# A change to a kernel

A Trainium2 kernel in raw Bass. Each change is traced through the code before it is run; then its result is given, and at the end why.

## The inputs

From the reference program:

~~~python
D_MODEL = 1024
BATCH = 1
SEQ = 256
DEPTH = 2
N_HEADS = 8
N_KV_HEADS = 2
HEAD_DIM = 64
GQA_GROUP = N_HEADS // N_KV_HEADS
WINDOW = 128
ATTN_BLOCK = WINDOW
Q_DIM = N_HEADS * HEAD_DIM
KV_DIM = N_KV_HEADS * HEAD_DIM
N_BUCKETS = 32
MAX_DISTANCE = 128
POOL_WINDOWS = (2, 4, 8, 16)
POOL_GROUPS = 4
POOL_GROUP_DIM = 128
POOL_DIM = POOL_GROUPS * POOL_GROUP_DIM
GMLP_CHUNK = 128
GMLP_GROUPS = 4
GMLP_DIM = 512
GMLP_GROUP_DIM = GMLP_DIM // GMLP_GROUPS
N_BRANCHES = 3
GATE_DIM = N_BRANCHES * D_MODEL
SPLIT_POINTS = (Q_DIM, Q_DIM + KV_DIM, Q_DIM + 2 * KV_DIM, Q_DIM + 2 * KV_DIM + POOL_DIM, Q_DIM + 2 * KV_DIM + POOL_DIM + GMLP_DIM, Q_DIM + 2 * KV_DIM + POOL_DIM + 2 * GMLP_DIM)
IN_DIM = Q_DIM + 2 * KV_DIM + POOL_DIM + 2 * GMLP_DIM + GATE_DIM
PEER_HEADS = 8
N_KEYS = 128
N_EXPERTS = N_KEYS * N_KEYS
PEER_TOPK = 16
PEER_QDIM = 256
PEER_HALF = PEER_QDIM // 2
PEER_BLOCK = 128
EPS = 1e-6
NEG_INF = -1e30
kernel_name = "hybrid_gated_swa_pool_gmlp_peer"
def setup_inputs(seed: int = 0) -> dict:
    key = jax.random.key(seed)
    ks = jax.random.split(key, 24)
    f32 = jnp.float32
    L, D = DEPTH, D_MODEL
    def nrm(k, shape, scale):
        return jax.random.normal(k, shape, f32) * scale
    return {
        "x": nrm(ks[0], (BATCH, SEQ, D), 1.0),
        "rel_bias": nrm(ks[1], (N_BUCKETS, N_HEADS), 0.5),
        "final_gain": 1.0 + nrm(ks[2], (D,), 0.02),
        "attn_norm_gain": 1.0 + nrm(ks[3], (L, D), 0.02),
        "w_in": nrm(ks[4], (L, D, IN_DIM), D ** -0.5),
        "b_gate": nrm(ks[5], (L, GATE_DIM), 0.02),
        "attn_sinks": nrm(ks[6], (L, N_HEADS), 0.5),
        "w_pool": nrm(ks[7], (L, POOL_GROUPS, POOL_GROUP_DIM, POOL_GROUP_DIM), POOL_GROUP_DIM ** -0.5),
        "pool_scale": 1.0 + nrm(ks[8], (L, POOL_DIM), 0.02),
        "gmlp_v_gain": 1.0 + nrm(ks[9], (L, GMLP_DIM), 0.02),
        "w_spatial": nrm(ks[10], (L, GMLP_GROUPS, GMLP_CHUNK, GMLP_CHUNK), GMLP_CHUNK ** -0.5),
        "b_spatial": 1.0 + nrm(ks[11], (L, GMLP_GROUPS, GMLP_CHUNK), 0.02),
        "w_branch_a": nrm(ks[12], (L, Q_DIM, D), Q_DIM ** -0.5),
        "w_branch_b": nrm(ks[13], (L, POOL_DIM, D), POOL_DIM ** -0.5),
        "w_branch_c": nrm(ks[14], (L, GMLP_DIM, D), GMLP_DIM ** -0.5),
        "w_out": nrm(ks[15], (L, D, D), D ** -0.5),
        "ffn_norm_gain": 1.0 + nrm(ks[16], (L, D), 0.02),
        "peer_w_query": nrm(ks[17], (L, D, PEER_HEADS * PEER_QDIM), D ** -0.5),
        "peer_sub_keys1": nrm(ks[18], (L, N_KEYS, PEER_HALF), PEER_HALF ** -0.5),
        "peer_sub_keys2": nrm(ks[19], (L, N_KEYS, PEER_HALF), PEER_HALF ** -0.5),
        "peer_expert_u": nrm(ks[20], (L, N_EXPERTS, D), D ** -0.5),
        "peer_expert_v": nrm(ks[21], (L, N_EXPERTS, D), PEER_HEADS ** -0.5),
    }
def setup_inputs(seed=0):
    import zlib
    import numpy as np
    out = dict(_drawn_inputs(seed))
    spreads = {}
    factors = {'final_gain': 2.777,
     'b_gate': 2.976,
     'attn_sinks': 4.851,
     'gmlp_v_gain': 3.179,
     'b_spatial': 2.674}
    for name, (base, spread) in spreads.items():
        noise = np.random.default_rng([zlib.crc32(name.encode()), seed]).standard_normal(out[name].shape)
        drawn = base * np.exp(spread * noise) if base else spread * noise
        out[name] = __import__('jax').numpy.asarray(drawn.astype(out[name].dtype))
    for name, factor in factors.items():
        out[name] = (out[name] * factor).astype(out[name].dtype)
    return out
~~~

## The kernel

This version passes the check below. Parts that the changes do not touch are left out, as marked.

~~~python
from contextlib import ExitStack
import numpy as np
import concourse.bass as bass
from concourse import mybir
F32 = mybir.dt.float32
F32R = mybir.dt.float32r
U32 = mybir.dt.uint32
ALU = mybir.AluOpType
ACT = mybir.ActivationFunctionType
AX = mybir.AxisListType
P = 128
D = 1024
KD = D // P
S = 256
TT = S // P
DEPTH = 2
HEADS, HD = 8, 64
QC = HEADS * HD // P
WINDOW = 128
BUCKETS, MAX_DIST = 32, 128
# ... lines 21 to 24 left out
PH, TOPK, NK = 8, 16, 128
HALF_N = 512
EPS = 1e-6
NEG = -1e30
# ... lines 29 to 36 stand in the diff
T_V = T_K + 1
T_PZ = T_V + 1
T_GU = T_PZ + GROUPS
T_GV = T_GU + GROUPS
T_MIX = T_GV + 4
MIX_HALF = BR * 6
T_WO = T_MIX + 2 * MIX_HALF
# ... lines 44 to 50 stand in the diff
T_HU = T_PU + PARKED
T_TU = T_HU + HELD
T_PV = T_TU + TAIL
T_MU = T_PV + EARLY
# ... lines 55 to 68 stand in the diff
C_WSP = C_WPOOL + GROUPS * P
C_AGAIN = C_WSP + GROUPS * P
C_FGAIN = C_AGAIN + KD
C_BGATE = C_FGAIN + KD
C_PSCALE = C_BGATE + BR * KD
# ... lines 74 to 78 left out
K_ID = 0
K_IOTA = K_ID + P
# ... lines 81 to 84 left out
K_END = K_OH + NDIST
PLAN = (
    [("h1T", "V")] * 4 + [("q", "A")] * 2 + [("kv", "A")] + [("lg0", "V")] * 2 + [("lg1", "V")] * 4
# ... lines 88 to 94 stand in the diff
NBANK = 8
NGV = sum(who == "V" for _, who in PLAN)
NGA = NG - NGV
# ... lines 98 to 110 left out
def program(nc, x_in, stream, consts_in, rel_in, fgain_in, out):
    ctx = ExitStack()
    with ctx:
        def sb(name, shape, dt=F32):
            return ctx.enter_context(nc.sbuf_tensor(name, shape, dt))
        def sem(name):
            return ctx.enter_context(nc.semaphore(name))
        area_base = -(-nc.sbuf_base // 32) * 32
        area = sb("area", [P, S * NK])
# ... lines 120 to 126 stand in the diff
        coef = sb("coef", [P, 2, 2, S], F32R)
# ... lines 128 to 133 stand in the diff
            a = used[0] if at is None else at
            if at is None:
                used[0] += n
# ... lines 137 to 147 left out
        gates_t = area[:, :].rearrange("p (e t) -> p e t", t=S)
# ... lines 149 to 182 left out
        row = part(TT, PH, 2, NK)
# ... lines 184 to 188 left out
        ca = part(TT, PH, TOPK, dt=U32)
        cb = part(TT, PH, TOPK, dt=U32)
        eq = part(PH, TOPK, TOPK)
# ... lines 192 to 211 stand in the diff
        ident = ids[:, K_ID:K_ID + P]
        iota = ids[:, K_IOTA:K_IOTA + P]
        cinv = maps[:, 0:GROUPS * S].rearrange("p (g t) -> p g t", g=GROUPS)
        tril = maps[:, GROUPS * S:]
        loaded = [sem(f"loaded{i}") for i in range(RING)]
        tiles_used = sem("tiles_used")
        x_loaded = sem("x_loaded")
# ... lines 219 to 229 left out
        lo_pool = sem("lo_pool")
        lo_vector = sem("lo_vector")
# ... lines 232 to 239 left out
        groups_done = sem("groups_done")
        taken_v = sem("taken_v")
        taken_a = sem("taken_a")
# ... lines 243 to 248 left out
        vhat_ready = sem("vhat_ready")
        gm_ready = sem("gm_ready")
        merged_ready = sem("merged_ready")
# ... lines 252 to 257 stand in the diff
        act_done = sem("act_done")
        held_stored = [sem(f"held_stored{i}") for i in range(2)]
        held_loaded = [sem(f"held_loaded{i}") for i in range(2)]
        product_ready = sem("product_ready")
        coef_hi = sem("coef_hi")
        coef_ready = sem("coef_ready")
        x_ready = sem("x_ready")
        fgain_loaded = sem("fgain_loaded")
# ... lines 266 to 272 stand in the diff
            sp.dma_start(x[:, :, :], x_in.rearrange("b (t p) d -> p (b t) d", p=P)).then_inc(x_loaded, 16)
            sp.dma_start(ids[:, :], consts_in[:, 0:2 * P]).then_inc(consts_loaded, 16)
            sp.dma_start(oh, consts_in[0:BUCKETS + 1, K_OH:K_END]).then_inc(rel_loaded, 16)
            sp.dma_start(relx[0:BUCKETS, :], rel_in).then_inc(rel_loaded, 16)
            def load(n, s, l):
                sp.dma_start(ring[:, s, :], stream[bass.ds(l * NT + n, 1)].rearrange("a p c -> (a p) c"))\
# ... lines 279 to 285 stand in the diff
                    load(s, s, l)
                sp.wait_ge(params_ready, l + 1)
                sp.dma_start(maps, consts_in[:, K_CINV:K_OH]).then_inc(maps_loaded, 16)
                for s in range(RING):
                    sp.wait_ge(lo_pool, l * LOP + (s + 2))
                    load(RING + s, s, l)
                sp.wait_ge(rel_written, 16)
                sp.dma_start(bias, bass.AP(scratch.tensor, P - 1, [[NDIST - 1, P], [P * NDIST, HEADS], [1, 2 * P]]))\
                    .then_inc(bias_loaded, 16)
                with sp.Fori(2, T_PU // RING + 1) as r:
                    for s in range(RING):
                        sp.wait_ge(lo_pool, l * LOP + r * RING + (s - RING + 2))
                        load(r * RING + s, s, l)
                def store(b, k):
                    sp.wait_ge(act_done, l * NK + b + 1)
                    sp.dma_start(held[bass.ds(b, 1)].rearrange("a p t -> (a p) t"), act[:, k, :])\
                        .then_inc(held_stored[k], 16)
                def load_behind(r, s):
                    sp.wait_ge(lo_pool, l * LOP + r * RING + (T_PU + s + 2))
# ... lines 305 to 309 left out
                with sp.Fori(1, PARKED // RING) as r:
                    for s in range(RING):
                        load_behind(r, s)
# ... lines 313 to 325 stand in the diff
                        reload(r * RING + s, s % 2)
                with sp.Fori(0, EARLY // RING - 1) as r:
                    for s in range(RING):
                        load_v(r, s, True)
                for s in range(RING):
# ... lines 331 to 346 stand in the diff
            for t in range(TT):
                sp.wait_ge(out_ready, t + 1)
                sp.dma_start(out.rearrange("b (t p) d -> p (b t) d", p=P)[:, t, :], x[:, t, :]).then_inc(out_written, 16)
            sp.wait_ge(out_written, 16 * TT)
        @block.gpsimd
        def _(pool):
            pool.memset(relx[BUCKETS:BUCKETS + 1, :], NEG).then_inc(rel_low, 1)
            pool.sem_inc(lo_pool, 1)
            pool.wait_ge(rel_low, 1)
            pool.wait_ge(rel_loaded, 32)
            pool.tensor_copy(relw.rearrange("p (h r) -> p h r", h=HEADS),
                             relx.unsqueeze(2).to_broadcast([BUCKETS + 1, HEADS, P // HEADS])).then_inc(rel_wide, 1)
            pool.wait_ge(rel_vector, 1)
            pool.wait_ge(loaded[RING - 1], 16)
            pool.dma_start(scratch.rearrange("h (r i) d -> (h r) i d", i=HEADS),
                           relv.unsqueeze(1).to_broadcast([P, HEADS, NDIST])).then_inc(rel_written, 16)
            pool.wait_ge(consts_loaded, 16)
            def subtract(s):
                pool.tensor_tensor(halves[:, s, 1, :], ring[:, s, :], halves[:, s, 0, :].bitcast(F32), ALU.subtract)\
                    .then_inc(lo_pool, 1)
# ... lines 367 to 373 stand in the diff
                low(3, 3, l)
                pool.wait_ge(maps_loaded, l * 16 + 16)
# ... lines 376 to 382 stand in the diff
                with pool.Fori(0, (MAIN - 1) // 2) as r:
                    low(r * 4 + (T_MU + 1), 1, l)
                    low(r * 4 + (T_MU + 3), 3, l)
                low(NT - 3, 1, l)
        @block.scalar
        def _(a):
            eps = stat[:, 15:16]
            one = stat[:, 12:13]
            def roots(base, wait):
                def squares(i):
                    wait(i)
                    hf, t = divmod(i, TT)
# ... lines 395 to 401 left out
                a.activation(stat[:, 0:2], stat[:, 0:2], ACT.Identity, bias=eps, scale=1.0 / D).then_inc(scal, 1)
                squares(3)
                a.wait_ge(scal, base + 5)
                for t in range(TT):
# ... lines 406 to 414 stand in the diff
                    a.wait_ge(loaded[s], l * (16 * NT // RING) + (n - s) * (16 // RING) + 16)
                    a.activation(halves[:, s, 0, :], ring[:, s, :], ACT.Copy).then_inc(hi_done, 1)
                def high_up_to(last):
                    while next_tile[0] <= last:
                        n = next_tile[0]
                        if n >= RING:
                            a.wait_ge(tiles_used, l * NT + (n - RING + 1))
                        high(n, n % RING)
                        next_tile[0] += 1
                def group(name):
                    while PLAN[g[0]][1] != "A":
                        g[0] += 1
                    assert PLAN[g[0]][0] == name, (PLAN[g[0]], name)
                    a.wait_ge(groups_done, l * NG + (g[0] + 1))
                    g[0] += 1
                    return bank[bank_of(g[0] - 1)]
# ... lines 431 to 436 left out
                roots(l * NSCAL, lambda i: a.wait_ge(x_ready, l * 4 + (i + 1)))
                for n in range(2):
                    a.wait_ge(loaded[n], l * (16 * NT // RING) + 16)
                    a.activation(par[:, n * TILE:(n + 1) * TILE], ring[:, n, :], ACT.Copy).then_inc(scal, 1)
                a.wait_ge(scal, l * NSCAL + 7)
                a.sem_inc(params_ready, 1)
# ... lines 443 to 477 left out
                for n in range(2):
                    b = group("pT0")
                    a.activation(pT0[:, 4 * n:4 * n + 4, :], b[:, :].rearrange("p (c t) -> p c t", c=4), ACT.Copy)\
                        .then_inc(taken_a, 1)
                for n in range(4):
                    b = group("pT1")
                    a.activation(pT1[:, 4 * n:4 * n + 4, :], b[:, :].rearrange("p (c t) -> p c t", c=4), ACT.Copy)\
                        .then_inc(taken_a, 1)
                for c in range(QC):
                    b = group("attn")
                    a.activation(attnT[0:HD, c, :], b[0:HD, 0:S], ACT.Copy)
                    a.activation(attnT[HD:P, c, :], b[HD:P, S:], ACT.Copy).then_inc(taken_a, 1)
                for hf in range(2):
                    for br in range(BR):
                        if 3 * hf + br >= 2:
                            a.wait_ge(taken_v, l * NGV + taken_before(first("gate") + 4 * (3 * hf + br - 1))[0])
                        for n in range(2):
                            high_up_to(T_MIX + 6 * (3 * hf + br) + 2 * n + 1 + 3)
                            b = group("gate")
                            for c in range(2):
                                col = C_BGATE + br * KD + hf * 4 + 2 * n + c
                                i = a.activation(sig[:, (3 * hf + br) % 2, 2 * n + c, :], b[:, c * S:(c + 1) * S],
                                                 ACT.Sigmoid, bias=par[:, col:col + 1])
# ... lines 501 to 506 stand in the diff
                    b = group("qq")
                    a.activation(qqT[:, h], b[:, :].rearrange("p (c t) -> p c t", c=2), ACT.Copy).then_inc(taken_a, 1)
                for n in range(8):
                    b = group("score")
                    a.activation(row[:, n // 4, 2 * (n % 4):2 * (n % 4) + 2].rearrange("p h c k -> p (h c k)"),
                                 b[:, :], ACT.Copy).then_inc(taken_a, 1)
                def gelu(k):
                    a.activation(act[:, k, :], bank_u[k][:, 0:S], ACT.Gelu_apprx_tanh).then_inc(act_done, 1)
                def park(r, s):
                    a.wait_ge(tiles_used, l * NT + r * RING + (T_PU + s + 1))
                    a.wait_ge(held_stored[s % 2], l * (8 * (EARLY - 2)) + r * (8 * RING) + 16 * (s // 2 + 1))
# ... lines 518 to 520 left out
                def turn(r, s):
                    a.wait_ge(tiles_used, l * NT + r * RING + (T_PU + s + 1))
# ... lines 523 to 528 left out
                a.activation(sel[:, 2], sel[:, 2], ACT.Exp).then_inc(gexp_ready, 1)
                a.activation(stat[:, 13:14], one, ACT.Gelu_apprx_tanh)
                with a.Fori(EXP_AT, PARKED // RING - 1) as r:
                    for s in range(RING):
# ... lines 533 to 562 stand in the diff
                        high(r * RING + (T_PV + RING + s), s)
                def main(p, s, block=None, last=False):
                    a.wait_ge(tiles_used, l * NT + p + (T_MU + 1))
                    if not last:
                        high(p + (T_MU + RING), s)
                    if block is not None:
                        k = 1 if s == 1 else 0
                        a.wait_ge(coef_ready, l * NK + block - 1)
# ... lines 571 to 582 left out
            roots(NSCAL * DEPTH, lambda i: a.wait_ge(x_ready, 4 * DEPTH + (i + 1)))
        @block.vector
        def _(v):
            v.memset(stat[:, 12:13], 1.0)
            v.memset(stat[:, 15:16], EPS).then_inc(chain, 1)
            v.sem_inc(lo_vector, 1)
            v.wait_ge(x_loaded, 16)
# ... lines 590 to 596 stand in the diff
                    ins.then_inc(chain, 1)
                    v.wait_ge(chain, l * NCHAIN + links[0])
                g = [0]
                def group(name):
                    while PLAN[g[0]][1] != "V":
                        g[0] += 1
                    assert PLAN[g[0]][0] == name, (PLAN[g[0]], name)
                    v.wait_ge(groups_done, l * NG + (g[0] + 1))
                    g[0] += 1
                    return bank[bank_of(g[0] - 1)]
# ... lines 607 to 609 left out
                def transposed(name, col):
                    for n in range(2):
# ... lines 612 to 617 left out
                        for t in range(TT):
                            v.wait_ge(hi_rows, l * 8 + (0 if name == "h1T" else 4) + 2 * n + t + 1)
                            hi, lo = (hT[:, c, 4 * n:4 * n + 4, t * P:(t + 1) * P] for c in range(2))
# ... lines 621 to 698 left out
                for hf in range(2):
                    for br in range(BR):
                        for n in range(2):
# ... lines 702 to 705 left out
                            v.wait_ge(taken_a, l * NGA + taken_before(g[0])[1])
                            if br == 0:
                                v.tensor_tensor(m, s, y, ALU.mult).then_inc(taken_v, 1)
# ... lines 709 to 717 left out
                for hf in range(2):
                    for t in range(TT):
                        b = group("wo")
                        xs = x[:, t, hf * HALF_N:(hf + 1) * HALF_N]
                        v.tensor_tensor(xs, xs, b[:, :], ALU.add).then_inc(taken_v, 1)
                rstd(3, 2, 4)
                diagonals()
                transposed("h2T", C_FGAIN)
                def then_search(ins):
                    links[0] += 1
# ... lines 728 to 734 stand in the diff
                    for t, h, c in rows:
                        i = v.max(val[:, t, h, c, 8 * k:8 * k + 8], row[:, t, h, c, :])
                    then_search(i)
                    for t, h, c in rows:
                        i = v.max_index(idx[:, t, h, c, 8 * k:8 * k + 8], val[:, t, h, c, 8 * k:8 * k + 8], row[:, t, h, c, :])
# ... lines 740 to 773 left out
                for c, rank in ((0, caf), (1, cbf)):
                    for t in range(TT):
# ... lines 776 to 780 left out
                        link(v.tensor_reduce(sel[:, c, t].rearrange("p (h j) -> p h j", h=PH), eq, AX.X, ALU.add))
                v.wait_ge(gexp_ready, l + 1)
                gs = small[:, 0:16].rearrange("p (t h) -> p t h", t=TT)
                link(v.tensor_reduce(gs, gate, AX.X, ALU.add))
                link(v.reciprocal(gs, gs))
# ... lines 786 to 812 stand in the diff
                        v.wait_ge(held_loaded[k], l * (8 * (EARLY - 2)) + (b - k) * 8)
                    else:
                        v.wait_ge(act_done, l * NK + (b if block is None else block) + 1)
                    full = act[:, k, :]
                    v.tensor_tensor(full, full, gates_t[:, bass.ds(b if block is None else block, 1), :].rearrange("p e t -> p (e t)"),
                                    ALU.mult).then_inc(product_ready, 1)
                    v.wait_ge(product_ready, l * NK + b + 1)
                    v.wait_ge(tiles_used, l * NT + used_at)
                    v.tensor_copy(coef[:, k, 0, :], full).then_inc(coef_hi, 1)
# ... lines 822 to 828 stand in the diff
                    for s in range(RING):
                        b = r * RING + s
                        gated(b, s % 2, b + T_PV, s, b + (T_PV - 1), block=r * RING + (s - 2))
                gated(EARLY, 0, T_MU + 2, 2, T_MU - 1)
                gated(EARLY + 1, 1, T_MU + 4, 0, T_MU)
                with v.Fori(1, MAIN // 2 - 1) as r:
                    for k in range(2):
# ... lines 836 to 845 stand in the diff
            v.reciprocal(stat[:, 4:6], stat[:, 2:4]).then_inc(rstd_ready, 1)
            v.wait_ge(fgain_loaded, 16)
            v.wait_ge(rstd_ready, 3 * DEPTH + 1)
            for t in range(TT):
                v.scalar_tensor_tensor(x[:, t, :], x[:, t, :], stat[:, 4 + t:5 + t], ring[:, 0, :], ALU.mult, ALU.mult)\
# ... lines 851 to 863 stand in the diff
                    prev = last_in_bank(g[0])
                    if prev is not None:
                        tv, ta = taken_before(prev + 1)
                        if PLAN[prev][1] == "V":
                            pe.wait_ge(taken_v, l * NGV + tv)
                        else:
                            pe.wait_ge(taken_a, l * NGA + ta)
                    g[0] += 1
                    return bank[bank_of(g[0] - 1)]
                def tile(n, k):
                    pe.wait_ge(lo_pool, l * LOP + n + 2)
# ... lines 875 to 880 left out
                def columns(n, o, second=None):
                    w = tile(n, KD)
                    for k in range(KD):
# ... lines 884 to 886 left out
                        if k == 0:
                            one.then_inc(tiles_used, 1)
# ... lines 889 to 910 left out
                for t in range(TT):
                    for k in range(KD):
                        rows = [hT[:, c, k, t * P:(t + 1) * P] for c in range(2)]
# ... lines 914 to 918 left out
                for blk, per in ((0, 4), (1, 2)):
                    width = (blk + 1) * P
                    for n in range(HEADS // per):
                        b = group(f"lg{blk}")
                        for u in range(per):
                            h = per * n + u
                            rows = slice(0, HD) if h < 4 else slice(HD, P)
# ... lines 926 to 935 left out
                for c in range(2):
                    for kh in range(2):
                        w = tile(T_GV + 2 * c + kh, 4)
                        for t in range(TT):
                            for k in range(4):
                                rows = [hT[:, e, 4 * kh + k, t * P:(t + 1) * P] for e in range(2)]
# ... lines 942 to 988 left out
                for hf in range(2):
                    for br, mixed in enumerate(mixed_h):
                        t0 = T_MIX + hf * MIX_HALF + br * 6
                        for n in range(2):
# ... lines 993 to 995 left out
                            i.then_inc(groups_done, 1)
                        if hf == 0:
                            pe.wait_ge(mixed_ready, l * BR + br + 1)
                        for n in range(2):
                            b = group("branch")
                            w = tile(t0 + 4 + n, 4)
                            for c in range(2):
                                for k in range(4):
# ... lines 1004 to 1006 left out
                                    if c == 0 and k == 0:
                                        one.then_inc(tiles_used, 1)
                            i.then_inc(groups_done, 1)
                b = [[group("wo") for _ in range(TT)] for _ in range(2)]
                for n, (hf, kq) in enumerate(WO_ORDER):
                    w = tile(T_WO + n, 2)
                    pe.wait_ge(merged_ready, l * 4 + kq + 1)
                    for t in range(TT):
                        for k in range(2):
                            rows = [merged_h[:, e, 2 * kq + k, t * P:(t + 1) * P] for e in range(2)]
                            one, i = product(b[hf][t][:, :], rows, (w[:, 0, k], w[:, 1, k]), kq == 0 and k == 0,
                                             kq == 3 and k == 1)
                            if t == 0 and k == 0:
                                one.then_inc(tiles_used, 1)
# ... lines 1021 to 1030 stand in the diff
                for h in range(PH):
                    b = group("qq")
                    for c in range(2):
                        i = columns(T_WQ + 2 * h + c, b[:, c * S:(c + 1) * S], l * 4 + 4 if h + c == 0 else None)
                    i.then_inc(groups_done, 1)
                pe.wait_ge(taken_a, l * NGA + taken_before(first("score"))[1])
                for n in range(8):
# ... lines 1038 to 1043 left out
                    i.then_inc(groups_done, 1)
                def u_product(s, k, opens=False, chunks=range(KD)):
                    w = halves[:, s].rearrange("p h (k c) -> p h k c", k=KD)
                    for c in chunks:
                        one, i = product(bank_u[k][:, 0:S], (w[:, 0, c], w[:, 1, c]), (hT[:, 0, c], hT[:, 1, c]), c == 0,
                                         c == KD - 1)
                        if opens and c == 0:
# ... lines 1051 to 1067 stand in the diff
                        pe.wait_ge(act_done, l * NK + (s - 1))
                    u_product(s, s % 2, opens=s == 0)
                def parked(r, s):
                    pe.wait_ge(lo_pool, l * LOP + r * RING + (T_PU + s + 2))
                    pe.wait_ge(act_done, l * NK + r * RING + (s - 1))
                    u_product(s, s % 2)
                with pe.Fori(1, PARKED // RING - 1) as r:
                    for s in range(RING):
                        parked(r, s)
                for s in range(RING):
# ... lines 1078 to 1114 stand in the diff
                with pe.Fori(0, MAIN // 2 - 1) as r:
                    u_main(r * 2 + (EARLY + 1), 1, 1)
                    v_product(r * 2 + EARLY, 2, 0)
                    u_main(r * 2 + (EARLY + 2), 3, 0)
                    v_product(r * 2 + (EARLY + 1), 0, 1)
# ... lines 1120 to 1140 left out
def lay_out(inp):
# ... lines 1142 to 1147 left out
    for l in range(DEPTH):
# ... lines 1149 to 1169 left out
        for hf in range(2):
# ... lines 1171 to 1175 left out
        wo = inp["w_out"][l].reshape(4, 2, P, 2, HALF_N).transpose(3, 0, 2, 1, 4).reshape(2, 4, P, TILE)
# ... lines 1177 to 1208 left out
~~~

## The check

Each version is built for the chip and then run in the instruction-level simulator with its race detector on. The run must end, and the outputs must be finite and agree with the reference within bounds. A version can fail by a data race, a semaphore race, a deadlock, NaN or inf, wrong values, a read of memory that it has not written, or a refusal by the build. The simulator fills memory that was never written with NaN and refuses most reads of bytes that still belong to an earlier tile.

## Change 1, to the kernel above

~~~diff
--- before.py
+++ after.py
@@ -29,8 +29,8 @@
 LOW = -3e38
 TILE = 1024
 RING = 4
-STEPS = 4
-BODY = 32
+FOUR = 4
+SETS = S // FOUR
 T_PARAM = 0
 T_Q = T_PARAM + 2
 T_K = T_Q + QC
@@ -44,7 +44,7 @@
 T_WQ = T_WO + 8
 T_PU = T_WQ + 2 * PH
 PARKED = 44
-HELD = 48
+HELD = 64
 TAIL = 4
 BESIDE = HELD + TAIL
 EARLY = PARKED + BESIDE
@@ -55,14 +55,12 @@
 NT = T_PU + 2 * NK
 assert T_PU % RING == 0 and PARKED % RING == 0 and HELD % RING == 0 and NK % RING == 0 and TAIL == RING == 4
 MAIN = NK - EARLY
-CHUNKS = 3
 EXP_AT = 8
 SEL_AT = 2
-PER = BODY * CHUNKS // KD
-assert PER * (S // 2 // BODY) == HELD and PER % RING == 0
+assert SETS == HELD
 HIS = NT - 2
-LOP = T_HU + MAIN
-LOV = BESIDE + NK
+LOP = T_PV + MAIN
+LOV = NK
 TERMS = ((0, 0), (0, 1), (1, 0))
 C_SK = 0
 C_WPOOL = C_SK + 2 * NK
@@ -88,7 +86,7 @@
     + [("pz", "V")] * 2 + [("gu", "A")] * 2 + [("gv", "A")] * 2 + [("pT0", "A")] * 2 + [("pT1", "A")] * 4
     + [("attn", "A")] * 4 + [("gmlp", "V")] * 2 + [("pool", "V")] * 2
     + ([("gate", "A")] * 2 + [("branch", "V")] * 2) * (2 * BR)
-    + [("wo", "V")] * 4 + [("h2T", "V")] * 4 + [("qq", "A")] * 8 + [("score", "A")] * 8 + [("sel", "A")] * 2
+    + [("wo", "V")] * 4 + [("h2T", "V")] * 4 + [("qq", "A")] * 8 + [("score", "A")] * 8
 )
 WO_ORDER = [(hf, 2 * half + kq) for half in range(2) for hf in range(2) for kq in range(2)]
 NG = len(PLAN)
@@ -120,7 +118,9 @@
         assert nc.sbuf_base == area_base + 4 * S * NK
         ring = sb("ring", [P, RING, TILE])
         halves = sb("halves", [P, RING, 2, TILE], F32R)
+        x_base = -(-nc.sbuf_base // 32) * 32
         x = sb("x", [P, TT, D])
+        assert nc.sbuf_base == x_base + 4 * TT * D
         hT = sb("hT", [P, 2, KD, S], F32R)
         act = sb("act", [P, 2, S])
         coef_base = -(-nc.sbuf_base // 32) * 32
@@ -128,6 +128,7 @@
         assert nc.sbuf_base == coef_base + 4 * 2 * 2 * S
         ids = sb("ids", [P, 2 * P])
         stat = sb("stat", [P, 16])
+        weight = sb("weight", [P, SETS, 2])
         used = [0]
         def part(*shape, dt=F32, at=None):
             n = int(np.prod(shape))
@@ -192,20 +193,23 @@
         sel = part(3, TT, P)
         used[0] = max(used[0], used_mix)
         assert used[0] <= S * NK, used[0]
-        x_row = x[:, :, :].rearrange("p t d -> p (t d)")
-        selT = x_row[:, 0:3 * S].rearrange("p (c t) -> p c t", c=3)
-        onehot1 = x_row[:, 3 * S:7 * S].rearrange("p (s u k) -> p s u k", s=STEPS, u=2)
-        onehot2 = nc.alloc_sbuf_tensor_at("onehot2", [P, STEPS, 2, NK], F32, offset=coef_base)
+        x_home = nc.dram_tensor("x_home", (P, TT, D), F32).ap()
+        onehot1 = coef[:, :, :, :].rearrange("p k a t -> p (k a t)").rearrange("p (b u k) -> p b u k", b=2, u=FOUR)
+        onehot2 = nc.alloc_sbuf_tensor_at("onehot2", [P, 2, FOUR, 2, NK], F32R, offset=x_base)
+        weight_hi = onehot2[:, 1, 0].rearrange("p h k -> p (h k)")
+        relw_home = nc.alloc_sbuf_tensor_at("rel_rows", [P, NK], F32, offset=coef_base)
         bank = [ctx.enter_context(nc.psum_tensor(f"bank{i}", [P, HALF_N], F32)) for i in range(NBANK)]
         acc = bank[0:4]
-        bank_g = bank[4:6]
         bank_u = bank[6:8]
+        bank_g = bank[2:6]
+        key1T, key2T = (bank[0][:, c * S:(c + 1) * S] for c in range(2))
+        weightT, weight_low = (bank[1][:, c * S:(c + 1) * S] for c in range(2))
         idf = bank[4][:, :].rearrange("p (t h c r) -> p t h c r", t=TT, h=PH, c=2)
         caf, cbf = (bank[5][:, c * S:(c + 1) * S].rearrange("p (t h r) -> p t h r", t=TT, h=PH) for c in range(2))
         act_row = act[:, :, :].rearrange("p s t -> p (s t)")
         relv = act_row[:, 0:NDIST]
         relx = act_row[0:BUCKETS + 1, NDIST:NDIST + HEADS]
-        relw = onehot2[0:BUCKETS + 1, 0, 0, :]
+        relw = relw_home[0:BUCKETS + 1, :]
         oh = area[0:BUCKETS + 1, S * NK - NDIST:S * NK]
         scratch = nc.dram_tensor("rel_scratch", (HEADS, P, NDIST), F32).ap()
         held = nc.dram_tensor("held_blocks", (EARLY, P, S), F32).ap()
@@ -252,6 +256,14 @@
         shifted_ready = sem("shifted_ready")
         gexp_ready = sem("gexp_ready")
         sel_ready = sem("sel_ready")
+        x_saved = sem("x_saved")
+        sel_turned = sem("sel_turned")
+        weights_hi = sem("weights_hi")
+        weights_low = sem("weights_low")
+        mask_ready = sem("mask_ready")
+        low_ready = sem("low_ready")
+        low_placed = sem("low_placed")
+        side_copied = sem("side_copied")
         onehots_ready = sem("onehots_ready")
         outer_done = sem("outer_done")
         table_ready = sem("table_ready")
@@ -266,7 +278,6 @@
         out_ready = sem("out_ready")
         out_written = sem("out_written")
         NQ = S // 2
-        NG4 = S // 4
         block = ctx.enter_context(nc.Block())
         @block.sync
         def _(sp):
@@ -279,7 +290,7 @@
                     .then_inc(loaded[s], 16)
             for k in range(2):
                 sp.sem_inc(held_stored[k], 16)
-            with sp.Fori(0, DEPTH) as l:
+            for l in range(DEPTH):
                 sp.wait_ge(lo_pool, l * LOP + 1)
                 sp.wait_ge(lo_vector, l * LOV + 1)
                 for s in range(RING):
@@ -313,13 +324,13 @@
                         store(r * RING + (s - 2), s % 2)
                 with sp.Fori(0, BESIDE // RING) as r:
                     for s in range(RING):
-                        sp.wait_ge(lo_vector, l * LOV + r * RING + (s + 2))
+                        sp.wait_ge(lo_pool, l * LOP + r * RING + (T_HU + s + 2))
                         load(r * RING + (T_HU + RING + s), s, l)
                         store(r * RING + (PARKED + s - 2), s % 2)
                 def reload(b, k):
                     sp.dma_start(act[:, k, :], held[bass.ds(b, 1)].rearrange("a p t -> (a p) t")).then_inc(held_loaded[k], 16)
                 def load_v(r, s, more):
-                    sp.wait_ge(lo_vector, l * LOV + r * RING + (BESIDE + s + 2))
+                    sp.wait_ge(lo_vector, l * LOV + r * RING + (s + 2))
                     load(r * RING + (T_PV + RING + s), s, l)
                     if more:
                         sp.wait_ge(coef_ready, l * NK + r * RING + (s + 1))
@@ -331,16 +342,18 @@
                     load_v(EARLY // RING - 1, s, s < 2)
                 for s in range(RING):
                     if s in (0, 1, 3):
-                        sp.wait_ge(lo_pool, l * LOP + (T_HU + 1 + (1, 2, 0, 3)[s]))
+                        sp.wait_ge(lo_pool, l * LOP + (T_PV + 1 + (1, 2, 0, 3)[s]))
                     else:
-                        sp.wait_ge(lo_vector, l * LOV + (BESIDE + EARLY + 2))
+                        sp.wait_ge(lo_vector, l * LOV + (EARLY + 2))
                     load(T_MU + RING + s, s, l)
+                sp.wait_ge(outer_done, (l + 1) * NQ)
+                sp.dma_start(x[:, :, :], x_home).then_inc(x_loaded, 16)
                 with sp.Fori(2, 2 * MAIN // RING) as r:
                     for s in range(RING):
                         if s % 2:
-                            sp.wait_ge(lo_pool, l * LOP + r * 2 + (T_HU + 1 + (s - 1) // 2))
+                            sp.wait_ge(lo_pool, l * LOP + r * 2 + (T_PV + 1 + (s - 1) // 2))
                         else:
-                            sp.wait_ge(lo_vector, l * LOV + r * 2 + (BESIDE + EARLY - 1 + s // 2))
+                            sp.wait_ge(lo_vector, l * LOV + r * 2 + (EARLY - 1 + s // 2))
                         load(r * RING + (T_MU + s), s, l)
             sp.wait_ge(x_ready, 4 * DEPTH + 4)
             sp.dma_start(ring[:, 0, :], fgain_in).then_inc(fgain_loaded, 16)
@@ -367,7 +380,7 @@
             def low(n, s, l):
                 pool.wait_ge(hi_done, l * HIS + n - 1)
                 subtract(s)
-            with pool.Fori(0, DEPTH) as l:
+            for l in range(DEPTH):
                 pool.wait_ge(params_ready, l + 1)
                 pool.sem_inc(lo_pool, 2)
                 low(2, 2, l)
@@ -376,7 +389,7 @@
                 for g in range(GROUPS):
                     i = pool.tensor_tensor(wsp[:, g, :], par[:, C_WSP + g * P:C_WSP + (g + 1) * P], tril, ALU.mult)
                 i.then_inc(wsp_ready, 1)
-                with pool.Fori(1, T_HU // RING) as r:
+                with pool.Fori(1, T_PV // RING) as r:
                     for s in range(RING):
                         low(r * RING + s, s, l)
                 low(T_MU, 0, l)
@@ -406,9 +419,8 @@
                     i = a.activation(stat[:, 2 + t:3 + t], stat[:, 6 + t:7 + t], ACT.Sqrt, bias=stat[:, t:t + 1],
                                      scale=1.0 / D)
                 i.then_inc(root_ready, 1)
-            a.sem_inc(table_ready, 2)
             a.wait_ge(chain, 1)
-            with a.Fori(0, DEPTH) as l:
+            for l in range(DEPTH):
                 g = [0]
                 next_tile = [2]
                 def high(n, s):
@@ -501,6 +513,7 @@
                             i.then_inc(taken_a, 1)
                 high_up_to(T_WO + 7 + 3)
                 roots(l * NSCAL + 9, lambda i: a.wait_ge(taken_v, l * NGV + taken_before(first("wo") + i + 1)[0]))
+                a.dma_start(x_home, x[:, :, :]).then_inc(x_saved, 16)
                 high_rows("h2T")
                 for h in range(PH):
                     high_up_to(T_WQ + 2 * h + 1 + 3)
@@ -533,30 +546,40 @@
                         turn(r, s)
                 for s in range(RING):
                     if s == SEL_AT:
-                        for t in range(TT):
-                            b = group("sel")
-                            a.activation(selT[:, :, t * P:(t + 1) * P], b[:, 0:3 * P].rearrange("p (c t) -> p c t", c=3),
-                                         ACT.Copy).then_inc(taken_a, 1)
+                        a.wait_ge(sel_turned, l + 1)
+                        a.wait_ge(x_saved, l * 16 + 16)
+                        a.activation(weight[:, :, :], weightT.rearrange("p (n u) -> p n u", u=FOUR)[:, :, 2:], ACT.Copy)
+                        a.activation(weight_hi, weightT, ACT.Copy).then_inc(weights_hi, 1)
                     turn(PARKED // RING - 1, s)
-                def hold(n, i):
-                    a.wait_ge(tiles_used, l * NT + n + (T_HU + i + 1))
-                    high(n + (T_HU + RING + i), i % RING)
-                    a.wait_ge(held_stored[i % 2], l * (8 * (EARLY - 2)) + n * 8 + (8 * PARKED + 16 * (i // 2 + 1)))
+                def hold(i):
+                    a.wait_ge(tiles_used, l * NT + (T_HU + i + 1))
+                    high(T_HU + RING + i, i % RING)
+                    a.wait_ge(held_stored[i % 2], l * (8 * (EARLY - 2)) + (8 * PARKED + 16 * (i // 2 + 1)))
                     gelu(i % 2)
-                with a.Fori(0, NQ // BODY) as j:
-                    def table(g4):
-                        a.wait_ge(outer_done, l * NQ + j * BODY + (STEPS + 2 * (g4 + 1)))
-                        a.activation(gates_t[:, :, bass.ds(j * (2 * BODY) + 4 * g4, 4)],
-                                     bank_g[g4 % 2][:, :].rearrange("p (t e) -> p e t", t=4), ACT.Copy)\
-                            .then_inc(table_ready, 1)
-                    for q in range(BODY):
-                        if q % 2:
-                            table(q // 2)
-                        for c in range(CHUNKS * q, CHUNKS * (q + 1)):
-                            if c % KD == KD - 1:
-                                hold(j * PER, c // KD)
+                def weighted(n):
+                    a.wait_ge(low_placed, l * SETS + n + 1)
+                    for u in range(2, FOUR):
+                        rows = onehot2[:, n % 2, u, 0, :]
+                        i = a.activation(rows, rows.bitcast(F32), ACT.Copy, scale=weight[:, n, u - 2:u - 1])
+                    i.then_inc(onehots_ready, 1)
+                def side(q):
+                    a.wait_ge(outer_done, l * NQ + q + 1)
+                    a.activation(gates_t[:, :, 2 * q:2 * q + 2],
+                                 bank_g[q % 4][:, :].rearrange("p (t h e) -> p h e t", t=2, h=2)[:, 0], ACT.Copy)\
+                        .then_inc(side_copied, 1)
+                a.wait_ge(weights_hi, l + 1)
+                weighted(0)
+                for n in range(SETS):
+                    if n >= 1:
+                        side(2 * n - 2)
+                        side(2 * n - 1)
+                    if n + 1 < SETS:
+                        weighted(n + 1)
+                    hold(n)
+                side(NQ - 2)
+                side(NQ - 1)
                 for i in range(TAIL):
-                    hold(HELD, i)
+                    hold(HELD + i)
                 with a.Fori(0, EARLY // RING) as r:
                     for s in range(RING):
                         a.wait_ge(tiles_used, l * NT + r * RING + (T_PV + s + 1))
@@ -590,7 +613,7 @@
             v.sem_inc(x_ready, 4)
             v.wait_ge(rel_product, 1)
             v.tensor_copy(relv, bank[0][:, 0:NDIST]).then_inc(rel_vector, 1)
-            with v.Fori(0, DEPTH) as l:
+            for l in range(DEPTH):
                 links = [1]
                 def link(ins):
                     links[0] += 1
@@ -728,7 +751,7 @@
                     ins.then_inc(chain, 1)
                     v.wait_ge(chain, l * NCHAIN + links[0])
                     v.memset(stat[:, 14:15], 0.0)
-                v.wait_ge(taken_a, l * NGA + NGA - 2)
+                v.wait_ge(taken_a, l * NGA + NGA)
                 v.memset(stat[:, 14:15], 0.0)
                 rows = [(t, h, c) for t in range(TT) for h in range(PH) for c in range(2)]
                 for k in range(2):
@@ -786,27 +809,48 @@
                 for t in range(TT):
                     i = v.tensor_tensor(gate[:, t], gate[:, t], gs[:, t].unsqueeze(2).to_broadcast([P, PH, TOPK]), ALU.mult)
                 i.then_inc(sel_ready, 1)
+                v.wait_ge(sel_turned, l + 1)
+                v.wait_ge(x_saved, l * 16 + 16)
+                v.wait_ge(weights_hi, l + 1)
+                v.tensor_tensor(weight_low, weightT, weight_hi.bitcast(F32), ALU.subtract).then_inc(weights_low, 1)
+                v.wait_ge(weights_low, l + 1)
+                def add_side(q):
+                    v.wait_ge(side_copied, l * NQ + q + 1)
+                    g2 = gates_t[:, :, 2 * q:2 * q + 2]
+                    v.tensor_tensor(g2, g2, bank_g[q % 4][:, :].rearrange("p (t h e) -> p h e t", t=2, h=2)[:, 1], ALU.add)\
+                        .then_inc(table_ready, 1)
+                def onehots(n, between=None):
+                    if n >= 2:
+                        v.wait_ge(outer_done, l * NQ + 2 * (n - 1))
+                    ts = slice(n * FOUR, (n + 1) * FOUR)
+                    keys1, keys2, low_weights = (c[:, ts].unsqueeze(2).to_broadcast([P, FOUR, NK])
+                                                 for c in (key1T, key2T, weight_low))
+                    numbers = iota.unsqueeze(1).to_broadcast([P, FOUR, NK])
+                    hi, lo = (onehot2[:, n % 2, :, c, :] for c in range(2))
+                    v.tensor_tensor(hi, keys2, numbers, ALU.is_equal).then_inc(mask_ready, 1)
+                    if between is not None:
+                        add_side(between)
+                    v.wait_ge(mask_ready, l * SETS + n + 1)
+                    v.tensor_tensor(lo, hi.bitcast(F32), low_weights, ALU.mult).then_inc(low_ready, 1)
+                    v.tensor_tensor(onehot1[:, n % 2], keys1, numbers, ALU.is_equal)
+                    v.wait_ge(low_ready, l * SETS + n + 1)
+                    v.tensor_tensor(hi[:, 0:2], hi[:, 0:2].bitcast(F32),
+                                    weightT[:, n * FOUR:n * FOUR + 2].unsqueeze(2).to_broadcast([P, 2, NK]), ALU.mult)\
+                        .then_inc(low_placed, 1)
+                onehots(0)
+                onehots(1)
+                for n in range(1, SETS):
+                    if n + 1 < SETS:
+                        onehots(n + 1, 2 * n - 2)
+                    else:
+                        add_side(2 * n - 2)
+                    add_side(2 * n - 1)
+                add_side(NQ - 2)
+                add_side(NQ - 1)
                 def low(n, s):
                     v.wait_ge(hi_done, l * HIS + n - 1)
                     v.tensor_tensor(halves[:, s, 1, :], ring[:, s, :], halves[:, s, 0, :].bitcast(F32), ALU.subtract)\
                         .then_inc(lo_vector, 1)
-                with v.Fori(0, NQ // BODY) as j:
-                    v.wait_ge(taken_a, l * NGA + NGA)
-                    def onehots(q):
-                        s = q % STEPS
-                        v.wait_ge(outer_done, l * NQ + j * BODY + (q + 1))
-                        for u in range(2):
-                            key1, key2, weight = (selT[:, c, bass.ds(j * (2 * BODY) + (2 * q + u), 1)] for c in range(3))
-                            v.tensor_scalar(onehot1[:, s, u, :], iota, key1, None, ALU.is_equal)
-                            i = v.tensor_scalar(onehot2[:, s, u, :], iota, key2, weight, ALU.is_equal, ALU.mult)
-                        i.then_inc(onehots_ready, 1)
-                    for q in range(BODY):
-                        for i in range(PER):
-                            if q == max(KD * i // CHUNKS - 1, 0):
-                                low(j * PER + (T_HU + i), i % RING)
-                        onehots(q)
-                for i in range(TAIL):
-                    low(T_TU + i, i)
                 def gated(b, k, n, s, used_at, block=None, last=False):
                     low(n, s)
                     if block is not None and not last:
@@ -822,7 +866,7 @@
                     v.wait_ge(coef_hi, l * NK + b + 1)
                     v.tensor_tensor(coef[:, k, 1, :], full, coef[:, k, 0, :].bitcast(F32), ALU.subtract)\
                         .then_inc(coef_ready, 1)
-                v.wait_ge(table_ready, l * NG4 + (NG4 + 2))
+                v.wait_ge(table_ready, (l + 1) * NQ)
                 for s in range(RING):
                     gated(s, s % 2, s + T_PV, s, s + (T_PV - 1), block=(s - 2) % EARLY, last=s < 2)
                 with v.Fori(1, EARLY // RING) as r:
@@ -836,10 +880,12 @@
                         gated(r * 2 + (EARLY + k), k, r * 4 + (T_MU + 2 + 2 * k), (2, 0)[k], r * 4 + (T_MU - 1 + 2 * k))
                 gated(NK - 2, 0, NT - 2, 2, NT - 5)
                 gated(NK - 1, 1, NT - 1, 3, NT - 3)
+                v.wait_ge(x_loaded, 16 * (l + 2))
                 v.wait_ge(tiles_used, l * NT + NT)
                 for hf in range(2):
                     for t in range(TT):
-                        v.tensor_copy(x[:, t, hf * HALF_N:(hf + 1) * HALF_N], acc[2 * t + hf][:, :]).then_inc(x_ready, 1)
+                        xs = x[:, t, hf * HALF_N:(hf + 1) * HALF_N]
+                        v.tensor_tensor(xs, xs, acc[2 * t + hf][:, :], ALU.add).then_inc(x_ready, 1)
                 v.wait_ge(x_ready, l * 4 + 8)
                 assert links[0] == NCHAIN + 1, links[0]
             v.wait_ge(root_ready, 3 * DEPTH + 1)
@@ -851,13 +897,12 @@
                     .then_inc(out_ready, 1)
         @block.tensor
         def _(pe):
-            pe.sem_inc(outer_done, STEPS)
             pe.wait_ge(consts_loaded, 16)
             pe.wait_ge(rel_loaded, 32)
             pe.wait_ge(rel_wide, 1)
             pe.matmul(bank[0][:, 0:NDIST], relw, oh, start=True, stop=True).then_inc(rel_product, 1)
             pe.wait_ge(rel_vector, 1)
-            with pe.Fori(0, DEPTH) as l:
+            for l in range(DEPTH):
                 g = [0]
                 def group(name):
                     assert PLAN[g[0]][0] == name, (PLAN[g[0]], name)
@@ -1021,10 +1066,6 @@
                         if kq == 3:
                             i.then_inc(groups_done, 1)
                 pe.wait_ge(taken_v, l * NGV + taken_before(first("h2T"))[0])
-                for t in range(TT):
-                    for hf in range(2):
-                        pe.matmul(acc[2 * t + hf][:, :], ident, x[:, t, hf * HALF_N:(hf + 1) * HALF_N], start=True,
-                                  stop=True)
                 pe.wait_ge(diag_ready, l * 2 + 2)
                 transpose_rows("h2T")
                 pe.wait_ge(scaled, l * 4 + 3)
@@ -1051,17 +1092,17 @@
                             one.then_inc(tiles_used, 1)
                     if chunks[-1] == KD - 1:
                         i.then_inc(tiles_used, 1)
-                def v_product(b, s, k):
-                    pe.wait_ge(lo_vector, l * LOV + b + (BESIDE + 2))
+                def v_product(b, s, k, opens=False):
+                    pe.wait_ge(lo_vector, l * LOV + b + 2)
                     pe.wait_ge(coef_ready, l * NK + b + 1)
                     for t in range(TT):
-                        for a, e in TERMS:
+                        for n, (a, e) in enumerate(TERMS):
                             for hf in range(2):
                                 i = pe.matmul(acc[2 * t + hf][:, :], coef[:, k, a, t * P:(t + 1) * P],
-                                              halves[:, s, e, hf * HALF_N:(hf + 1) * HALF_N], start=False, stop=True,
+                                              halves[:, s, e, hf * HALF_N:(hf + 1) * HALF_N], start=opens and n == 0, stop=True,
                                               skip_group_check=True)
                     i.then_inc(tiles_used, 1)
-                pe.wait_ge(taken_a, l * NGA + NGA - 2)
+                pe.wait_ge(taken_a, l * NGA + NGA)
                 for s in range(RING):
                     pe.wait_ge(lo_pool, l * LOP + (T_PU + s + 2))
                     if s >= 2:
@@ -1078,37 +1119,35 @@
                     if s == SEL_AT:
                         pe.wait_ge(sel_ready, l + 1)
                         for t in range(TT):
-                            b = group("sel")
-                            for c in range(3):
-                                i = pe.transpose(b[:, c * P:(c + 1) * P], sel[:, c, t, :], ident)
-                            i.then_inc(groups_done, 1)
+                            for c, o in enumerate((key1T, key2T, weightT)):
+                                i = pe.transpose(o[:, t * P:(t + 1) * P], sel[:, c, t, :], ident)
+                        i.then_inc(sel_turned, 1)
                         assert g[0] == NG
                     parked(PARKED // RING - 1, s)
-                def held(n, i, chunks):
-                    if 0 in chunks:
-                        pe.wait_ge(lo_vector, l * LOV + n + (i + 2))
-                        pe.wait_ge(act_done, l * NK + n + (PARKED + i - 1))
-                    u_product(i % RING, i % 2, chunks=chunks)
-                with pe.Fori(0, NQ // BODY) as j:
-                    for q in range(BODY):
-                        s, g4 = q % STEPS, q // 2
-                        pe.wait_ge(onehots_ready, l * NQ + j * BODY + (q + 1))
-                        if q % 2 == 0:
-                            pe.wait_ge(table_ready, l * NG4 + j * (BODY // 2) + (g4 + 1))
+                def held(i):
+                    pe.wait_ge(lo_pool, l * LOP + (T_HU + i + 2))
+                    pe.wait_ge(act_done, l * NK + (PARKED + i - 1))
+                    u_product(i % RING, i % 2)
+                for n in range(SETS):
+                    held(n)
+                    pe.wait_ge(onehots_ready, l * SETS + n + 1)
+                    for q in (2 * n, 2 * n + 1):
+                        if q >= 4:
+                            pe.wait_ge(table_ready, l * NQ + q - 3)
                         for u in range(2):
-                            o = (2 * q + u) % 4 * NK
-                            i = pe.matmul(bank_g[g4 % 2][:, o:o + NK], onehot1[:, s, u, :], onehot2[:, s, u, :],
-                                          start=True, stop=True)
+                            row = 2 * (q % 2) + u
+                            i = pe.matmul(bank_g[q % 4][:, u * S:(u + 1) * S], onehot1[:, n % 2, row, :],
+                                          onehot2[:, n % 2, row].rearrange("p h k -> p (h k)"), start=True, stop=True)
                         i.then_inc(outer_done, 1)
-                        for c in range(CHUNKS * q, CHUNKS * (q + 1)):
-                            held(j * PER, c // KD, [c % KD])
                 for i in range(TAIL):
-                    held(HELD, i, range(KD))
-                with pe.Fori(0, EARLY // RING) as r:
+                    held(HELD + i)
+                for s in range(RING):
+                    v_product(s, s, s % 2, opens=s == 0)
+                with pe.Fori(1, EARLY // RING) as r:
                     for s in range(RING):
                         v_product(r * RING + s, s, s % 2)
                 def u_main(b, s, k):
-                    pe.wait_ge(lo_pool, l * LOP + b + (T_HU - EARLY + 2))
+                    pe.wait_ge(lo_pool, l * LOP + b + (T_PV - EARLY + 2))
                     pe.wait_ge(act_done, l * NK + b - 1)
                     u_product(s, k)
                 u_main(EARLY, 0, 0)
~~~

### Trace

1. Hunks, in diff order.
- Constants: FOUR=4, SETS=64, HELD=64, so BESIDE=68, EARLY=112, MAIN=16, LOP=T_PV+16, LOV=128.
- PLAN loses the two "sel" groups.
- New `x_base`, `weight` [P,64,2], DRAM `x_home`. `onehot1` becomes a view of `coef`; `onehot2` (F32R) lies over `x`, with `weight_hi` at its [1,0] row; `rel_rows` lies at `coef_base`.
- `bank_g`=banks 2..5; `key1T`/`key2T` in bank 0; `weightT`/`weight_low` in bank 1.
- Eight new semaphores; layer loops become Python loops.
- SP: held loads wait on `lo_pool`, offsets shift, `x` is reloaded from `x_home`.
- Pool: lows run up to T_PV.
- Scalar: `table_ready` seed removed, `x` saved, new `weight`, `weighted`, `side`, unrolled `hold`.
- Vector: search wait NGA, new `weight_low`, `onehots`, `add_side`; held lows removed; final copy becomes an add.
- PE: `outer_done` seed and identity matmuls removed, `opens` added, transposes into banks 0 and 1, per-set outer products.

2. Counts. Pool per layer: `sem_inc(lo_pool, 2)`, lows 2..T_PV-1, `low(T_MU)`, 7×2 loop lows, `low(NT-3)`: T_PV+1+14+1 = T_PV+16 = LOP. Tile n<T_PV is done at n+2, which is what `held(i)` and the SP BESIDE loop wait for. `u_main(EARLY)` waits T_PV+2, the value after `low(T_MU)`. Vector lows come only from `gated`, 128 per layer = LOV; `v_product(0)` waits 2 = seed+1. The last SP main trip r=7, s=2 waits 14+111+1=126, within 129. `outer_done`, `side_copied` and `table_ready` each count 128 = NQ per layer; `onehots_ready`, `mask_ready`, `low_ready`, `low_placed` count 64. All agree.

3. Cycle among PE, scalar, vector? PE order: `held(n)`, wait `onehots_ready` n+1, outer q=2n, 2n+1. Scalar at trip n: `side(2n-2)`, `side(2n-1)`, `weighted(n+1)`, `hold(n)`. Trip 0: `weighted(0)`, `weighted(1)` need `onehots(0)`, `onehots(1)`, which wait on nothing from the loop. Trip 1: `side(0)`, `side(1)` need outer 1, 2 (PE n=0). `weighted(2)` needs `onehots(2, 0)`, which waits outer 2 and `side_copied` 1, both earlier. PE `held(2)` waits `act_done` PARKED+1, from `hold(0)`. PE q=4 waits `table_ready` 1, from `add_side(0)`. Trip 63: q=127 waits 124, `add_side(123)`, issued at vector n=62. No wait points forward.

4. The alias over `x`. `onehot2` is 2·4·2·128=2048 words = TT·D. The save is issued after `roots(...)` waited `taken_v` for all four "wo" groups. First writers under the new name: scalar `weight_hi` and vector `hi`, both after `wait_ge(x_saved, l*16+16)`. The reload waits `outer_done` (l+1)·128, the last PE read. The final add waits `x_loaded` 16·(l+2): 32, then 48. Closed. `weight_hi` is overwritten by `onehots(1)` only after `v.wait_ge(weights_low, l+1)`. `onehot1` slots: `onehots(n)` waits outer 2(n-1), covering set n-2; its write completes before `low_placed`'s instruction on the in-order vector queue, and reaches PE through `onehots_ready`. `gated` rewrites `coef` after `table_ready` 128.

5. Banks 2..5. A matmul on `bank_g[q%4]` waits `table_ready` q-3, i.e. `add_side(q-4)`; `side(q)` precedes `add_side(q)` by `side_copied`. Banks 4, 5 held `idf`, `caf`, `cbf`, read by vector before `sel_ready`. `v_product(0)` writes banks 0..3 after `coef_ready`, behind `table_ready` 128; `start=opens and n == 0` opens each of the four banks once. Each instruction in `onehots` and `add_side` has one PSUM input, which is legal.

6. Bank 1, scalar against vector. Scalar reads `weightT` twice; the second carries `weights_hi`, and vector waits for it before `tensor_tensor(weight_low, weightT, weight_hi…)`. That instruction takes one PSUM input and writes fp32 into disjoint columns of the same bank on one engine. No cross-engine overlap.

7. The `weight` tile. Writer: `a.activation(weight[:, :, :], …)` without its own increment; the next instruction increments `weights_hi`, and `a.wait_ge(weights_hi, l + 1)` stands before `weighted(0)`. The Trainium skill (PSUM) states that the scalar queue is strict FIFO; the later completion covers the earlier write. Closed by that wait.

8. `hi` rows between vector instructions. Writer `tensor_tensor(hi, keys2, numbers)` increments `mask_ready`, waited before `lo` reads it; the in-place multiply of `hi[:, 0:2]` follows `wait_ge(low_ready)`, so the read of `hi` by `lo` is finished. Scalar touches rows 2, 3 after `low_placed`. Rows 0, 1 are rounded to F32R from `weightT` on vector, rows 2, 3 on scalar from `weight` (tokens 4n+2, 4n+3); `lo` carries weightT − hi. The matmul gives [hi | lo] per token, `side` copies h=0 and `add_side` adds h=1 to columns 2q, 2q+1 = 4n+2(q%2)+u. Indices agree with `row = 2*(q%2)+u`.

9. Does `gates_t` overwrite a live part of `area`? `gates_t` spans all of `area`, including `sel` and `par`. Its first write `side(0)` follows outer 1, which follows the transposes of `sel` on PE and `sel_turned`. Strided writes of `side(q+1)` and `add_side(q)` name disjoint elements (t columns differ). Is `side(q)` ordered against the previous layer's `gated` reads? Via `x_ready`, waited in `roots`. No conflict in the printed lines.

10. Removed blocks. The `group("sel")` call carried a wait that the bank's previous reader had finished. Without it, transposes into banks 0, 1 rely on `pe.wait_ge(taken_v, l * NGV + taken_before(first("h2T"))[0])`, all vector reads up to "wo", placed before the U products; closed. The removed `v.wait_ge(taken_a, NGA)` is replaced by `sel_turned`. The old PE wait NGA-2 equals the new NGA once "sel" is gone. `bank_of` and `last_in_bank` are left out; at layer 1 the first groups write banks 0..3 after vector read `acc`, which reaches PE through `x_ready` as the copy did, with the PE waits for it left out.

11. Name variable `row` in the PE loop. `row = 2*(q%2)+u` is assigned inside the tensor function, making `row` local there. The outer `row` tile is used by scalar and vector, in their own functions; the printed PE lines do not read it, and lines 1038 to 1043 are left out. With Python layer loops, `held` inside the PE function is likewise local, while SP uses the outer DRAM `held`.

12. Operand types. `onehot1` is a view of `coef`, so F32R like `onehot2`; both matmul operands match, moving width 256. Producers write F32R directly. `weighted` scales in place with a [P,1] fp32 pointer. The `x_home` DMAs are fp32 to fp32. After the reload, `x` is written under its own name before the add reads it; `coef` is rewritten whole under `coef`. `rel_rows` is read once at start, before `rel_product`. Space grows by 512 bytes per partition; the total cannot be formed.

13. `held_stored` waits. `hold(i)` waits 8·PARKED+16·(i//2+1); last i=67: 352+544=896 = 16 seed + 16·55 stores of odd blocks 1..109, matching `store(109)` at SP r=16, s=3 (64+44+3-2=109). Per-layer offset 8·110=880 agrees. The save `a.dma_start` increments `x_saved` once per layer, and `x_loaded` has one DMA in flight at a time.

14. Weighing. No printed line shows a cycle, a miscount or an unordered access. The riskiest new accesses are the `onehot2` alias over `x`, closed by `wait_ge(x_saved, …)`, `wait_ge(outer_done, (l+1)*NQ)` and `wait_ge(x_loaded, 16*(l+2))`, and the unincremented `onehot1` and `weight` writes, covered only by the completion of a later instruction on the same queue. The forecast is a pass, with a data race the likeliest alternative.

Verdict before the run: it passes the check (chance of passing: 62 in 100).

### Result

The version passed the check.

## Why change 1 passed

A near version failed with a data race:

~~~text
PsumBankConflict: PSUM bank conflict (core 0): DVE READ(bank1) and the earlier Activation READ(bank1) both use PSUM bank 1, partitions 0-31, and nothing orders them: the earlier instruction is Activation instruction #281 and engine DVE is only synchronized with Activation instructions through #280.
Prior Instruction I-1535 : ACT Activation out=[dt.float32@weight_set:[[128, 128], [1, 128]]] in=[dt.float32@bank1_set:[[512, 128], [1, 128]], 0, 1, 0] func=ActivationFunctionType.Copy  update:S[weight_half]++1
[cut]
~~~

From that version to this one (the hunks that bear on the fault; 4 others are left out):

~~~diff
--- before.py
+++ after.py
@@ -129,5 +129,5 @@
         ids = sb("ids", [P, 2 * P])
         stat = sb("stat", [P, 16])
-        weight = sb("weight", [P, P])
+        weight = sb("weight", [P, SETS, 2])
         used = [0]
         def part(*shape, dt=F32, at=None):
@@ -549,6 +549,6 @@
                         a.wait_ge(sel_turned, l + 1)
                         a.wait_ge(x_saved, l * 16 + 16)
+                        a.activation(weight[:, :, :], weightT.rearrange("p (n u) -> p n u", u=FOUR)[:, :, 2:], ACT.Copy)
                         a.activation(weight_hi, weightT, ACT.Copy).then_inc(weights_hi, 1)
-                        a.activation(weight[:, :], weightT[:, 0:P], ACT.Copy).then_inc(weight_half, 1)
                     turn(PARKED // RING - 1, s)
                 def hold(i):
@@ -558,13 +558,8 @@
                     gelu(i % 2)
                 def weighted(n):
-                    if n == SETS // 2:
-                        a.wait_ge(onehots_ready, l * SETS + n)
-                        a.activation(weight[:, :], weightT[:, P:S], ACT.Copy).then_inc(weight_half, 1)
                     a.wait_ge(low_placed, l * SETS + n + 1)
-                    a.wait_ge(weight_half, 2 * l + 1 + n // (SETS // 2))
                     for u in range(2, FOUR):
                         rows = onehot2[:, n % 2, u, 0, :]
-                        t = (n * FOUR + u) % P
-                        i = a.activation(rows, rows.bitcast(F32), ACT.Copy, scale=weight[:, t:t + 1])
+                        i = a.activation(rows, rows.bitcast(F32), ACT.Copy, scale=weight[:, n, u - 2:u - 1])
                     i.then_inc(onehots_ready, 1)
                 def side(q):
~~~

The easiest place to break was PSUM bank 1, which holds `weightT` and `weight_low` and is used by both scalar and vector. The Trainium skill (PSUM) states the rule: two engines on one bank and quadrant at once raise `PSUM_COLLISION`, reads against reads included. The message agrees, since it reports a DVE read against an Activation read.

In the passing version both scalar reads of bank 1 come before vector starts on it. `a.activation(weight[:, :, :], …)` is issued first and takes all 64×2 scales. The last read, `a.activation(weight_hi, weightT, ACT.Copy)`, carries `weights_hi`. Vector passes `v.wait_ge(weights_hi, l + 1)` before it first reads `weightT` in the layer, and `weighted` afterwards reads only SBUF (`rows` and `weight`).

The near version copied `weight[:, :]` from `weightT[:, 0:P]` after the `weights_hi` instruction and signalled `weight_half`, which in the printed hunks only scalar waits on. I-1535 writes `weight` from `bank1` and updates `weight_half`. It is Activation #281, and DVE is synchronized only through #280, which fits that first copy. The DVE side is cut; it is likely the `weight_low` subtract.

The second copy, at `n == SETS // 2`, would likely also overlap vector's bank 1 reads (not run). The passing version removes it.

The trace in hindsight. Step 6 decided it: the second scalar read of `weightT` carries `weights_hi`, and vector waits for it. Step 14 ranked the `onehot2` alias and the unincremented `onehot1` and `weight` writes as riskiest, whereas the near run points to bank 1. Step 9 placed `par` inside `area` from left-out lines. Steps 4, 10 and 11 also leaned on left-out lines (`roots`, `bank_of`, the score products). The pass shows, for the simulator only, that none of these points, nor the space total or the F32R rounding of `hi` against `weight_hi`, makes the check fail; it does not show what the left-out lines say. Steps 4, 6 and 7 take a later completion to cover an earlier unincremented instruction; the skill page states only queue order, and the chip was not run.

To carry over. When a change lets scalar and vector both use one PSUM bank, list every access of each engine to that bank, reads included. Check that what the other engine waits on covers the last of them, for example a semaphore on it or on a later compute instruction of the same engine.
